# A change to a kernel

A Trainium2 kernel in raw Bass. Each change is traced through the code before it is run; then its result is given, and at the end why.

## The inputs

From the reference program:

~~~python
D_MODEL = 1024
BATCH = 1
SEQ = 512
DEPTH = 2
CHUNK = 64
N_A_LAYERS = DEPTH // 2
N_B_LAYERS = DEPTH - N_A_LAYERS
RWKV_HEAD = 64
RWKV_HEADS = D_MODEL // RWKV_HEAD
DECAY_LORA = 64
A_LORA = 64
GATE_LORA = 160
LNX_EPS = 64e-5
DA_HEAD_DIM = 64
DA_HEADS = D_MODEL // (2 * DA_HEAD_DIM)
DA_V_DIM = 2 * DA_HEAD_DIM
ROPE_DIM = DA_HEAD_DIM // 4
ROPE_THETA = 500000.0
Q_BLOCK = 128
SUBLN_EPS = 1e-5
D_FF = ((8 * D_MODEL + 3 * 256 - 1) // (3 * 256)) * 256
NORM_EPS = 1e-6
MIX_WIDTH = D_MODEL
BRANCH = MIX_WIDTH // 2
GLA_HEADS = 4
GLA_DK = BRANCH // 2 // GLA_HEADS
GLA_DV = BRANCH // GLA_HEADS
GLA_RANK = 16
GLA_TAU = 16.0
GLA_CHUNK = 64
SGU_GROUPS = 4
SGU_CHUNK = 128
SGU_CH = BRANCH // SGU_GROUPS
RET_HEADS = 4
RET_DK = BRANCH // 2 // RET_HEADS
RET_DV = BRANCH // RET_HEADS
RET_CHUNK = 128
ROPE_BASE = 10000.0
POOL_WINDOWS = (2, 4, 8, 16)
POOL_CH = BRANCH // len(POOL_WINDOWS)
DN_ALPHA = (2 * DEPTH) ** 0.25
DN_BETA = (8 * DEPTH) ** -0.25
LN_EPS = 1e-5
def setup_inputs(seed=0):
    out = dict(first_inputs(seed))
    for name, value in second_inputs(seed + 1).items():
        if name != "x":
            out[name + "_2"] = value
    return out
def setup_inputs(seed=0):
    import zlib
    import numpy as np
    out = dict(_drawn_inputs(seed))
    spreads = {}
    factors = {'rw_w1': 3.249,
     'rw_w2': 3.244,
     'rw_lnx_w': 3.751,
     'kv_g': 3.315,
     'k_norm_g': 5.156,
     'da_q_norm_g': 4.976,
     'da_lam_q2': 3.169,
     'da_subln_g': 5.336,
     'l0_b_a_2': 8.0,
     'l0_gla_norm_g_2': 3.67,
     'l0_sgu_ln_g_2': 8.0,
     'l0_sgu_ln_b_2': 31.238,
     'l0_b_s_2': 3.28,
     'l1_ret_norm_g_2': 3.806,
     'l1_pool_scale_2': 8.0,
     'l1_ln_b_2': 2.806}
    for name, (base, spread) in spreads.items():
        noise = np.random.default_rng([zlib.crc32(name.encode()), seed]).standard_normal(out[name].shape)
        drawn = base * np.exp(spread * noise) if base else spread * noise
        out[name] = __import__('jax').numpy.asarray(drawn.astype(out[name].dtype))
    for name, factor in factors.items():
        out[name] = (out[name] * factor).astype(out[name].dtype)
    return out
~~~

## The kernel

This version passes the check below. Parts that the changes do not touch are left out, as marked.

~~~python
from contextlib import ExitStack
import numpy as np
import concourse.bass as bass
from concourse import mybir
F32 = mybir.dt.float32
F32R = mybir.dt.float32r
BF16 = mybir.dt.bfloat16
I32 = mybir.dt.int32
ALU = mybir.AluOpType
ACT = mybir.ActivationFunctionType
AX = mybir.AxisListType
P = 128
S = 512
D = 1024
KT = D // P
# ... lines 16 to 19 left out
CH = 64
# ... lines 21 to 29 left out
CORE_MASKS = ("incl", "strict", "four_t", "four_n", "eye", "lv2", "lv3", "lv4", "lv5")
CST_PARTS = ("ident", "ones", "blkmean", "allmean", "sel64", "sel128", "rot1", "rot2", "incl", "causal", "blk")
# ... lines 32 to 37 left out
def host_constants():
# ... lines 39 to 44 left out
    put("ident", np.eye(P))
# ... lines 46 to 67 left out
    put("incl", same & up)
# ... lines 69 to 193 left out
        self.before = {}
        self.user = {}
    def add(self, key, banks, eng):
        banks = (banks,) if isinstance(banks, int) else tuple(banks)
        self.n[eng] += 1
        self.info[key] = (banks, eng, len(self.order), self.n[eng])
        self.before[key] = [self.user[b] for b in banks if b in self.user]
        for b in banks:
            self.user[b] = ("job", key)
        self.order.append(key)
# ... lines 204 to 228 left out
          42: (("rrb", 0), ("rrb", 1)), 43: (("rrb", 2), ("rrb", 3))}
for _t in range(TT):
    for _at, _what in ((3, ("ks", _t + 1)), (4, ("gu", 2 * _t)), (5, ("gu", 2 * _t + 1)), (6, ("go", 2 * _t)),
                       (7, ("go", 2 * _t + 1))):
        if _what != ("ks", TT):
            EVEN_AT[5 * _t + _at] = (_what,)
    for _at, _what in ((10, ("ks", _t + 1)), (11, ("ru", _t)), (13, ("ro", _t))):
        if _what != ("ks", TT):
            ODD_AT[5 * _t + _at] = (_what,)
    EVEN_AT[23 + _t] = (("smean", _t),)
    EVEN_AT[27 + _t] = (("sq", _t),)
    ODD_AT[29 + _t] = (("rmean", _t),)
    ODD_AT[33 + _t] = (("pool", _t), ("sq", _t))
UNITS = ((0, 0), (1, 1), (0, 1), (1, 0))
NLV = 5
def tt_half(lv, q, r):
# ... lines 245 to 256 stand in the diff
            mine[f"{kind}{lv}"] = [(kind, tt, lv, 0), (kind, tt, lv, 1)]
# ... lines 258 to 264 stand in the diff
            out += [("bt", tt)]
        elif name in chain and tt:
            out += chain[name]
        elif name in mine and t:
            out += mine[name]
    return out
def make_jobs():
    j = Jobs()
    for k in range(KT):
        j.add(("xt", k), 4 + k % 2, "A")
    j.add(("rms", 0), 6, "A")
    j.add(("pv",), 7, "A")
    for n in ("a1", "w1", "a2", "w2", "k", "r", "g1", "v"):
        j.step(n)
    j.add(("ksq",), 4, "A")
    for k in range(KT):
        j.add(("kinv", k), 6 + k % 2, "D")
    low, high, third, fourth = (0, 1), (2, 3), (4, 5), (6, 7)
    for tt in range(TT + 1):
        for what, n, *lv in core_slots(tt):
            if what == "B" and n == KT:
                j.add(("bonus",), 5, "A")
            elif what == "AtX":
                j.add(("AtX", n), low, "D")
            elif what == "An":
                j.add(("An", n), high, "D")
            elif what == "At":
                j.add(("At", n), fourth, "D")
            elif what == "G":
                j.add(("G", n, *lv), high if lv[1] else low, "D")
# ... lines 295 to 303 stand in the diff
                j.add(("X", n), 4, "D")
            elif what == "U":
                j.add(("U", n), fourth, "A")
            elif what == "YS":
                j.add(("S", n), 4, "D")
                j.add(("Y", n), 5, "A")
    for k in range(KT):
        j.add(("gmean", k), 6 + k % 2, "D")
    j.add(("gvar",), 5, "A")
    for k in range(KT):
        j.add(("grstd", k), 4, "D")
        j.add(("vT", k), 5, "D")
        j.add(("bb", k), 6, "A")
        if k % 2:
            s = PL.first["g2"] + k // 2
            pr = (2 * (s % 2), 2 * (s % 2) + 1)
            j.before[("step", s)] = [j.user[b] for b in pr if b in j.user]
# ... lines 321 to 366 left out
        for what, i in EVEN_AT.get(n, ()):
# ... lines 368 to 389 left out
        for what, i in ODD_AT.get(n, ()):
# ... lines 391 to 427 left out
def build(nc, t, out):
    JB = make_jobs()
    ctx = ExitStack()
    with ctx:
# ... lines 432 to 434 left out
        def size(shape, dt):
            n = 2 if dt == BF16 else 4
            for s in shape[1:]:
                n *= s
            return (n + 31) // 32 * 32
        def at(name, shape, dt, offset):
            assert offset + size(shape, dt) <= end, (name, offset + size(shape, dt) - end)
            return nc.alloc_sbuf_tensor_at(name, shape, dt, offset=offset)
        def sb(name, shape, dt=F32):
            r = at(name, shape, dt, top[0])
            top[0] += size(shape, dt)
# ... lines 446 to 464 left out
        X_lo = sb("X_lo", [P, KT, S], F32R)
        arena = top[0]
        def here(offset):
            spot = [offset]
            def alloc(name, shape, dt=F32):
                r = at(name, shape, dt, spot[0])
                spot[0] += size(shape, dt)
                return r
            alloc.spot = spot
            return alloc
        a_ = here(arena)
        xtok = a_("xtok", [P, TT, D])
        prow = [a_("prow0", [P, P]), a_("prow1", [NROWS_B, P])]
        heads_f = a_("heads_f", [16, D])
        lamr = a_("lamr", [1, 256])
        lamp = a_("lamp", [1, 128])
# ... lines 481 to 490 stand in the diff
        kn_lo = here(sgf_at)("kn_lo", [16, S], F32R)
        kn_hi = here(sgf_at + size([P, S], F32))("kn_hi", [16, S], F32R)
        keep = a_("keep", [P, S])
        pchunk = a_("pchunk", [P, KT, NCH])
        mid_hi = a_("mid_hi", [P, S], F32R)
        mid_lo = a_("mid_lo", [P, S], F32R)
        midf_at = a_.spot[0]
        midf = a_("midf", [P, S])
        lvl = here(midf_at)("lvl", [P, len(CORE_MASKS), CH])
        xs = here(midf_at + size([P, len(CORE_MASKS), CH], F32))("xs", [P, KT, CH])
        Ti = here(midf_at - 2 * size([P, S], F32))("Ti", [P, 2, 2, 4, CH])
        b_ = here(midf_at - 2 * size([P, S], F32))
        grow = [b_("grow0", [P, S]), b_("grow1", [P, S])]
        mixk = [rt, here(midf_at + size([P, len(CORE_MASKS), CH], F32))("mixk", [P, S])]
        b_ = here(x_at + size([P, KT, S], F32))
        btok = b_("btok", [P, D])
        ktok = b_("ktok", [P, D])
        state = [b_(f"state{i}", [P, KT, CH]) for i in range(2)]
        us = b_("us", [P, 2, KT, CH])
        b_ = here(w_at)
        TT2 = [b_(f"TT{i}", [P, 2, 2, 2, 4, CH]) for i in range(2)]
        Gs = b_("Gs", [P, 2, KT, CH])
        Rb = b_("Rb", [P, 2, KT, CH])
        Rk = b_("Rk", [P, 2, KT, CH])
        AV = b_("AV", [P, 2, KT, CH])
        b_ = here(raw_at)
        At = b_("At", [P, 2, KT, CH])
        Lm = [b_(f"Lm{i}", [P, 2, KT, CH]) for i in range(2)]
        Ak = b_("Ak", [P, 2, KT, CH])
        b_ = here(arena + size([P, KT, S + 1], F32))
        sg_hi = b_("sg_hi", [P, 2, S], F32R)
        sg_lo = b_("sg_lo", [P, 2, S], F32R)
        gn_hi = b_("gn_hi", [16, S], F32R)
        gn_lo = b_("gn_lo", [16, S], F32R)
        bon_hi = b_("bon_hi", [16, S], F32R)
        bon_lo = b_("bon_lo", [16, S], F32R)
        b_ = here(arena + size([P, KT, S + 1], F32) + 2 * size([P, KT, S], F32))
        pt8 = b_("pt8", [P, 8, S])
        a_ = here(arena)
        hb_hi = a_("hb_hi", [P, FT, S], F32R)
        hb_lo = a_("hb_lo", [P, FT, S], F32R)
        sgate = a_("sgate", [P, 2, S])
        a_ = here(arena)
        ak = a_("ak", [P, KT, S])
        aq = a_("aq", [P, KT, S])
        av = a_("av", [P, TT, D])
        oT = a_("oT", [P, KT, S])
        rope = a_("rope", [P, 2, S])
        Pb = a_("Pb", [P, 6, S])
        PTs = a_("PTs", [P, 2, S])
        tq2 = a_("tq2", [P, 2, S])
        rth = a_("rth", [16, S])
        n_hi = a_("n_hi", [16, S], F32R)
        n_lo = a_("n_lo", [16, S], F32R)
        a_ = here(arena)
        mix = a_("mix", [P, KT, S])
        eqk = a_("eqk", [P, 4, S])
# ... lines 548 to 553 left out
        svt = here(a_.spot[0])("svt", [P, 2, S])
# ... lines 555 to 563 left out
        even_end = a_.spot[0]
        b_ = here((end - 5 * size([P, S], F32)) // 32 * 32)
        kt2 = b_("kt2", [P, 2, 256])
        posi = here(b_.spot[0])("posi", [P, S], I32)
        sT = b_("sT", [P, 2, S])
        est = [b_(f"est{i}", [P, 4, P]) for i in range(2)]
        assert even_end <= (end - 5 * size([P, S], F32)) // 32 * 32, (even_end - end) / 2048
        a_ = here(arena)
# ... lines 572 to 578 left out
        csn = here(a_.spot[0])("csn", [P, 2, S])
# ... lines 580 to 587 left out
        assert a_.spot[0] <= (end - 5 * size([P, S], F32)) // 32 * 32, (a_.spot[0] - end) / 2048
        a_ = here(arena)
        ost = a_("ost", [P, TT, D])
        psum = ctx.enter_context(nc.psum_tensor("psum", [P, 8, S], F32))
# ... lines 592 to 602 left out
        job_done = sem("job_done")
        job_a, job_d = sem("job_a"), sem("job_d")
# ... lines 605 to 651 left out
        def job_banks(key):
            return JB.info[key][0]
        def wait_done(eng, key):
            eng.wait_ge(job_done, JB.info[key][2] + 1)
        def wait_job(eng, key):
            _, who, _, n = JB.info[key]
            eng.wait_ge(job_a if who == "A" else job_d, n)
# ... lines 659 to 673 left out
        def c_(name, n=P, o=0):
            return cst[:, CST[name] + o:CST[name] + o + n]
# ... lines 676 to 681 left out
        def halves(h):
            return slice(64 * h, 64 * h + 64)
        def blocks(ap):
            return ap.rearrange("p b (k c) -> p (b k) c", c=CH)
        def whole(tile):
            return tile[:, :, :, :].rearrange("p b k c -> p (b k) c")
        def mask(name, n=2 * KT):
            at_ = CORE_MASKS.index(name)
            return lvl[:, at_:at_ + 1, :].to_broadcast([P, n, CH])
# ... lines 691 to 824 left out
        def _(pool):
# ... lines 826 to 855 left out
            for i in range(1, 4):
                low(PL.first_slot["k"] + i)
                for k in range(4 * i - 4, min(4 * i, KT)):
                    pool.wait_ge(w_sum, k + 1)
                    pool.tensor_tensor(u0[:, k, :], rf[:, k, :], u0[:, k, :], ALU.subtract).then_inc(w_before, 1)
# ... lines 861 to 867 left out
            for tt in range(TT):
                wait_job(pool, ("AtX", tt))
                for g in range(2):
                    for slot in range(2):
                        part = TT2[1][:, g, slot, 1, :, :]
                        pool.tensor_tensor(part, part, mask("eye", 4), ALU.add).then_inc(f_ready, 1)
                pool.wait_ge(at_copied, tt + 1)
                for lv in range(2, NLV + 1):
# ... lines 876 to 879 left out
                    pool.tensor_tensor(whole(Lm[(lv + 1) % 2]), whole(At), mask(f"lv{lv}"),
# ... lines 881 to 918 left out
        def _(act):
# ... lines 920 to 1069 left out
            def with_second(k):
                if k < 4:
                    sigmoids("a2", af, "rw_a0", k)
                else:
                    sigmoids("w2", u0, "rw_w0", k - 4)
            def key_tile(k):
                act.activation(sgf[:, k % 2, :], kf[:, k, :], ACT.Square, scale=pcol("rw_k_k", k)).then_inc(sq_k, 1)
                act.wait_ge(w_before, k + 1)
                act.activation(u0[:, k, :], u0[:, k, :], ACT.Exp, scale=-EXPW).then_inc(w_exp, 1)
                if k >= 2:
                    act.wait_ge(key_d, 5 * (k - 2) + 5)
                act.activation(mixk[k % 2][:, :], af[:, k, :], ACT.Identity, bias=oka[:, k:k + 1],
                               scale=pcol("rw_k_a", k)).then_inc(k_gain, 1)
                act.activation(pchunk[:, k, :], rf[:, k, CH - 1:S:CH], ACT.Exp, scale=-EXPW)
                act.activation(grow[k % 2][:, :], rf[:, k, :], ACT.Exp, scale=EXPW).then_inc(k_grow, 1)
                act.wait_ge(k_grow, k + 1)
                act.activation(rf[:, k, :], rf[:, k, :], ACT.Exp, scale=-EXPW).then_inc(r_decay, 1)
# ... lines 1087 to 1095 left out
            for i in range(4):
# ... lines 1097 to 1101 left out
                for m in range(2):
                    last = act.activation(kf[:, 2 * i + m, :], bank(step_banks(s)[m]), ACT.Copy)
# ... lines 1104 to 1136 left out
            for tt in range(TT + 1):
                for what, n, *lv in core_slots(tt):
# ... lines 1139 to 1141 left out
                    elif what == "At":
# ... lines 1143 to 1145 left out
                        act.activation(whole(At), blocks(psum[:, 6:8, :]), ACT.Copy).then_inc(at_copied, 1)
                    elif what == "T":
# ... lines 1148 to 1150 left out
                        if lv[0] < NLV:
                            act.activation(TT2[(lv[0] + 1) % 2][:, lv[1], :, :, :, :].rearrange("p b t k c -> p (b t k) c"),
                                           blocks(psum[:, b:b + 2, :]), ACT.Copy).then_inc(job_a, 1)
# ... lines 1154 to 1156 left out
                    elif what in ("bt", "kt"):
# ... lines 1158 to 1163 left out
                    elif what == "AV":
                        key = ("AV", n)
# ... lines 1166 to 1169 left out
                        act.activation(whole(AV), blocks(psum[:, b:b + 2, :]), ACT.Copy).then_inc(job_a, 1)
                    elif what == "U":
                        key = ("U", n)
                        wait_done(act, key)
                        h = halves(1 - n % 2)
                        act.activation(us[h, :, :, :].rearrange("p b k c -> p (b k) c"), blocks(psum[h, 6:8, :]),
                                       ACT.Copy).then_inc(job_a, 1)
                    elif what == "YS":
                        key = ("Y", n)
                        wait_done(act, key)
                        act.activation(rf[:, :, CH * n:CH * n + CH],
# ... lines 1181 to 1187 left out
            for k in range(KT):
# ... lines 1189 to 1191 left out
                act.activation(pt8[:, k % 2, :], rf[:, k, :], ACT.Square).then_inc(gn_q, 1)
# ... lines 1193 to 1197 left out
            for k in range(KT):
# ... lines 1199 to 1201 left out
                act.activation(pt8[:, 2 + k % 2, :], rf[:, k, :], ACT.Identity, bias=pcol("rw_lnx_b", k),
# ... lines 1203 to 1390 left out
        def _(dve):
# ... lines 1392 to 1450 left out
            def new_state(old, new, key):
                b = bank(job_banks(key)[0]).rearrange("p (h c) -> p h c", h=4)
                for half in range(2):
                    own = c_("blk")[:, 64 * half:64 * half + 1]
# ... lines 1455 to 1459 left out
                ins.then_inc(job_d, 1)
            def layer_norm(n):
# ... lines 1462 to 1470 left out
                dve.tensor_scalar(rt[:, :], bank(job_banks(("lm", n))[0]), 1.0 / D, None, ALU.mult).then_inc(job_d, 1)
# ... lines 1472 to 1519 left out
            def keys(k):
                wait_step(dve, PL.first["k"] + k // 2)
                dve.wait_ge(w_exp, k + 1)
                for to in (u0, af):
                    if to is af:
                        dve.wait_ge(k_gain, k + 1)
                    dve.scalar_tensor_tensor(out=to[:, k, :], in0=kf[:, k, :], scalar=pcol("rw_k_k", k),
# ... lines 1527 to 1529 left out
                dve.tensor_tensor(kf[:, k, :], kf[:, k, :], mixk[k % 2][:, :], ALU.mult).then_inc(key_d, 1)
                dve.wait_ge(k_grow, k + 1)
                dve.tensor_tensor(af[:, k, :], af[:, k, :], grow[k % 2][:, :], ALU.mult).then_inc(key_d, 1)
                dve.wait_ge(key_d, 5 * k + 3)
                dve.tensor_tensor(kf[:, k, :], kf[:, k, :], grow[k % 2][:, :], ALU.mult).then_inc(key_d, 1)
            def key_norm(k):
# ... lines 1536 to 1539 left out
                dve.scalar_tensor_tensor(out=u0[:, k, :], in0=u0[:, k, :], scalar=-1.0, in1=b, op0=ALU.mult,
                                         op1=ALU.mult)
                dve.tensor_tensor(af[:, k, :], af[:, k, :], b, ALU.mult).then_inc(job_d, 1)
            def receptance(i):
# ... lines 1544 to 1546 left out
                for m in range(2):
                    ins = dve.tensor_tensor(rf[:, 2 * i + m, :], rf[:, 2 * i + m, :], bank(step_banks(s)[m]), ALU.mult)
# ... lines 1549 to 1561 left out
            for k in range(KT):
                wait_step(dve, PL.first["w2"] + k // 2)
                dve.tensor_tensor_scan(rf[:, k, :], keep[:, :], u0[:, k, :], 0.0, ALU.mult, ALU.add).then_inc(w_sum, 1)
# ... lines 1565 to 1589 left out
            for tt in range(TT + 1):
                for what, n, *lv in core_slots(tt):
                    if what == "B" and n < KT:
                        if n >= 2:
                            dve.wait_ge(bon_pe, n - 1)
                        dve.scalar_tensor_tensor(out=xf[:, n % 2, :], in0=rf[:, n, :], scalar=pcol("rw_r_k", n),
                                                 in1=kf[:, n, :], op0=ALU.mult, op1=ALU.mult).then_inc(bon_d, 1)
                    elif what in ("AtX", "An"):
# ... lines 1598 to 1601 left out
                        for g in range(2):
                            ins = dve.tensor_tensor(TT2[1][:, g, :, kind, :, :], split_k(psum[:, b:b + 2, :], g),
                                                    lvl[:, None, CORE_MASKS.index("four_t" if kind else "four_n"),
                                                        None, :].to_broadcast([P, 2, 4, CH]), ALU.mult)
                        ins.then_inc(job_d, 1)
                    elif what == "At":
                        key = ("At", n)
                        wait_done(dve, key)
                        dve.tensor_tensor(whole(Lm[0]), blocks(psum[:, 6:8, :]), mask("four_t"), ALU.mult
                                          ).then_inc(job_d, 1)
                    elif what == "G":
                        key = ("G", n, *lv)
                        wait_done(dve, key)
                        b = job_banks(key)[0]
                        dve.tensor_tensor(Gs[:, :, 4 * lv[1]:4 * lv[1] + 4, :], split_k(psum[:, b:b + 2, :], 0),
                                          lvl[:, None, CORE_MASKS.index("eye"), None, :].to_broadcast([P, 2, 4, CH]),
                                          ALU.add).then_inc(job_d, 1)
# ... lines 1619 to 1632 stand in the diff
                        wait_done(dve, key)
                        wait_job(dve, ("AV", n // 2))
                        dve.tensor_tensor(xs[:, :, :], bank(job_banks(key)[0]).rearrange("p (k c) -> p k c", c=CH),
                                          AV[:, n % 2, :, :], ALU.add).then_inc(job_d, 1)
                    elif what == "YS":
                        key = ("S", n)
                        wait_done(dve, ("Y", n))
                        old, new = state[n % 2], state[(n + 1) % 2]
                        dve.tensor_tensor(new[:, :, :], bank(job_banks(key)[0]).rearrange("p (k c) -> p k c", c=CH),
                                          old[:, :, :], ALU.add).then_inc(job_d, 1)
                        wait_job(dve, key)
                        dve.tensor_tensor(new[:, :, :], new[:, :, :], pchunk[:, :, n:n + 1].to_broadcast([P, KT, CH]),
                                          ALU.mult).then_inc(s_new, 1)
            dve.wait_ge(sg_h, 1)
            dve.tensor_tensor(sg_lo[:, 0, :], sgf[:, 0, :], sg_hi[:, 0, :].bitcast(F32), ALU.subtract)
            dve.tensor_tensor(sg_lo[96:128, 1, :], sgf[96:128, 1, :], sg_hi[96:128, 1, :].bitcast(F32), ALU.subtract)
            dve.tensor_tensor(bon_lo[:, :], rt[0:16, :], bon_hi[:, :].bitcast(F32), ALU.subtract).then_inc(sg_l, 1)
            for k in range(KT):
                key = ("gmean", k)
                wait_done(dve, key)
                dve.tensor_tensor(rf[:, k, :], rf[:, k, :], bank(job_banks(key)[0]),
                                  ALU.subtract).then_inc(job_d, 1)
# ... lines 1655 to 1659 left out
            for k in range(KT):
                key = ("grstd", k)
                wait_done(dve, key)
                dve.tensor_tensor(rf[:, k, :], rf[:, k, :], bank(job_banks(key)[0]),
                                  ALU.mult).then_inc(job_d, 1)
# ... lines 1665 to 1667 left out
                dve.tensor_tensor(pt8[:, 4 + k % 2, :], pt8[:, 4 + k % 2, :], bank(job_banks(key)[0]),
                                  ALU.mult).then_inc(job_d, 1)
# ... lines 1670 to 1703 left out
            dve.tensor_copy(col[:, 24:28], bank(job_banks(("rtT",))[0], TT)).then_inc(job_d, 1)
            wait_job(dve, ("rtT",))
            dve.wait_ge(rope_in, 16)
            def att_part(n_, w, src, g, n):
                for what, k in ATT_AT.get(n, ()):
# ... lines 1709 to 1715 left out
                    elif what == "hinv":
                        wait_done(dve, key)
                        dve.scalar_tensor_tensor(out=src[:, k, :], in0=src[:, k, :], scalar=pcol(g),
                                                 in1=bank(job_banks(key)[0]), op0=ALU.mult,
                                                 op1=ALU.mult).then_inc(job_d, 1)
# ... lines 1721 to 1723 left out
            def rotate(n_, src, key, k):
                link(dve.tensor_tensor(tq2[:, 0, :], src[:, k, :], rope[:, 0, :], ALU.mult))
                wait_done(dve, key)
                dve.tensor_tensor(tq2[:, 1, :], bank(job_banks(key)[0]), rope[:, 1, :], ALU.mult).then_inc(job_d, 1)
# ... lines 1728 to 1760 left out
            for k in range(KT):
                key = ("oinv", k)
                wait_done(dve, key)
                dve.scalar_tensor_tensor(out=oT[:, k, :], in0=oT[:, k, :], scalar=col[:, 12:13],
                                         in1=bank(job_banks(key)[0]), op0=ALU.mult, op1=ALU.mult).then_inc(job_d, 1)
# ... lines 1766 to 1776 left out
            for m in range(2):
# ... lines 1778 to 1780 left out
                dve.tensor_scalar(gw[:, 2 + m, :], bank(job_banks(key)[0]), pcol("l0_b_a_2", m), 0.0, ALU.add,
                                  ALU.min).then_inc(job_d, 1)
# ... lines 1783 to 1793 left out
            def even_part(n):
                for what, i in EVEN_AT.get(n, ()):
# ... lines 1796 to 1799 left out
                    if what == "ks":
# ... lines 1801 to 1804 left out
                        for half in range(2):
                            ins = dve.tensor_tensor(
                                sT[:, i % 2, 256 * half:256 * half + 256].rearrange("p (h c) -> p h c", h=2),
                                bank(job_banks(key)[half], 256).rearrange("p (h c) -> p h c", h=2),
                                c_("incl")[:, None, :].to_broadcast([P, 2, P]), ALU.mult)
                        ins.then_inc(job_d, 1)
# ... lines 1811 to 1821 left out
                    elif what == "smean":
                        dve.tensor_tensor(esv[:, i, :], esv[:, i, :], ps, ALU.subtract).then_inc(job_d, 1)
# ... lines 1824 to 1829 left out
                    elif what == "wsT":
                        key = ("wsT",)
                        wait_done(dve, key)
                        dve.tensor_tensor(wsT[:, :, :], bank(job_banks(key)[0]).rearrange("p (g c) -> p g c", g=4),
                                          c_("causal")[:, None, :].to_broadcast([P, 4, P]), ALU.mult
                                          ).then_inc(job_d, 1)
                    elif what == "gorb":
                        dve.scalar_tensor_tensor(out=mix[:, i, :], in0=mix[:, i, :],
                                                 scalar=pcol("l0_gla_norm_g_2", i), in1=ps, op0=ALU.mult,
                                                 op1=ALU.mult).then_inc(job_d, 1)
                    elif what == "srb":
                        dve.scalar_tensor_tensor(out=esv[:, i, :], in0=esv[:, i, :],
                                                 scalar=pcol("l0_sgu_ln_g_2", i), in1=ps, op0=ALU.mult,
                                                 op1=ALU.mult).then_inc(job_d, 1)
# ... lines 1844 to 1846 left out
                    elif what == "sg":
                        dve.wait_ge(gate_p, i + 1)
                        dve.tensor_tensor(mix[:, 4 + i, :], mix[:, 4 + i, :], ps, ALU.mult).then_inc(job_d, 1)
# ... lines 1850 to 1874 left out
            def odd_part(n):
                for what, i in ODD_AT.get(n, ()):
# ... lines 1877 to 1880 left out
                    if what == "rt":
                        dve.tensor_tensor(orw[:, 1, :], ps, csn[:, 1, :], ALU.mult).then_inc(job_d, 1)
# ... lines 1883 to 1890 left out
                    elif what == "ks":
# ... lines 1892 to 1895 left out
                        dve.tensor_tensor(kt2[:, i % 2, :].rearrange("p (h c) -> p h c", h=4),
                                          bank(job_banks(key)[0], 256).rearrange("p (h c) -> p h c", h=4),
                                          cst[:, C_WST:C_WST + 4][:, :, None].to_broadcast([P, 4, HN]),
                                          ALU.mult).then_inc(job_d, 1)
# ... lines 1900 to 1905 left out
                        ins.then_inc(job_d, 1)
# ... lines 1907 to 1930 left out
                    elif what == "pool":
                        wait_product(dve, "ogd")
                        dve.scalar_tensor_tensor(out=omix[:, 4 + i, :], in0=ps, scalar=pcol("l1_pool_scale_2", i),
                                                 in1=ogd[:, i, :], op0=ALU.mult, op1=ALU.mult).then_inc(job_d, 1)
                    elif what == "rmean":
                        dve.tensor_tensor(omix[:, i, :], omix[:, i, :], ps, ALU.subtract).then_inc(job_d, 1)
                    elif what == "inv":
                        head_inverse(("rvar",), 8, on_hi, on_lo)
                    elif what == "rrb":
                        dve.scalar_tensor_tensor(out=omix[:, i, :], in0=omix[:, i, :],
                                                 scalar=pcol("l1_ret_norm_g_2", i), in1=ps, op0=ALU.mult,
                                                 op1=ALU.mult).then_inc(job_d, 1)
# ... lines 1943 to 1951 left out
            for i in range(2):
                for tt in range(1, TT, 2):
                    key = ("out", tt, i)
                    wait_done(dve, key)
                    dve.tensor_copy(ost[:, tt, S * i:S * i + S], bank(job_banks(key)[0])).then_inc(job_d, 1)
        @block.tensor
        def _(pe):
            order = [0]
            def begin(key):
                assert JB.order[order[0]] == key, (JB.order[order[0]], key)
                order[0] += 1
                wait_banks(pe, key)
                return job_banks(key)[0]
# ... lines 1965 to 2027 left out
            def norm_sum(i):
                begin(("rms", i))
                for k in range(KT):
                    pe.wait_ge(sq_ready, 8 * i + k + 1)
                    ins = pe.matmul(bank(6), c_("ones"), square_buffer(i)[:, k % 2, :], start=k == 0, stop=k == KT - 1)
                    ins.then_inc(sq_used if k < KT - 1 else job_done, 1)
            def head_sum(key, n, at, sel):
                b = begin(key)
                for k in range(n):
                    pe.wait_ge(hn_a, at + k + 1)
                    pe.matmul(psum[0:16, b, :], c_(sel, 16, 16 * k), xf[:, k % 2, :], start=k == 0,
                              stop=k == n - 1).then_inc(hn_pe if k < n - 1 else job_done, 1)
            pe.wait_ge(cst_in, 16)
            for k in range(KT):
                pe.wait_ge(x_in[k // 2], 16)
                b = begin(("xt", k))
                for tt in range(TT):
                    ins = pe.transpose(psum[:, b, P * tt:P * tt + P], xtok[:, tt, P * k:P * k + P], c_("ident"))
# ... lines 2046 to 2049 left out
            pe.transpose(psum[:, b, 0:P], prow[0][:, :], c_("ident"))
            pe.transpose(psum[:, b, P:P + NROWS_B], prow[1][:, :], cst[0:NROWS_B, CST["ident"]:CST["ident"] + NROWS_B]
                         ).then_inc(job_done, 1)
            def beside(name, i):
                def part(k):
                    key = (name, i, k)
                    if key in HEAD_SUM_AT:
# ... lines 2057 to 2062 left out
                        pe.matmul(psum[0:16, 4, :], c_("sel64", 16, 16 * n), sgf[:, n % 2, :], start=n == 0,
# ... lines 2064 to 2094 left out
            def product64(out, left, right, units=UNITS, ks=range(KT)):
                for k in ks:
                    for q, r in units:
                        ins = pe.matmul(out(q, r, k), left(q, r, k), right(q, r, k), start=True, stop=True,
                                        skip_group_check=True)
                return ins
            def tok(tt, r):
                return slice(P * tt + CH * r, P * tt + CH * r + CH)
            def pairs(key, tt, left, right, half):
                b = begin((key, tt))
                product64(lambda q, r, k: psum[halves(half(q, r)), b + q, CH * k:CH * k + CH],
                          lambda q, r, k: left[halves(q), k, tok(tt, r)],
                          lambda q, r, k: right[halves(q), k, tok(tt, r)]).then_inc(job_done, 1)
            for tt in range(TT + 1):
                for what, n, *lv in core_slots(tt):
                    if what == "B" and n:
                        if n == 1:
                            wait_banks(pe, ("bonus",))
                        elif n == KT:
                            order[0] += 1
                        pe.wait_ge(bon_d, n)
                        pe.matmul(psum[0:16, 5, :], c_("sel64", 16, 16 * (n - 1)), xf[:, (n - 1) % 2, :],
                                  start=n == 1, stop=n == KT).then_inc(bon_pe if n < KT else job_done, 1)
                    elif what == "AtX":
                        pairs("AtX", n, af, u0, lambda q, r: q ^ r)
                    elif what == "An":
                        pairs("An", n, u0, af, lambda q, r: r)
# ... lines 2122 to 2132 stand in the diff
                            wait_job(pe, ("An", n))
                            wait_job(pe, ("At", n))
                        else:
                            pe.wait_ge(level_ready, (NLV - 1) * n + lv - 1)
                            wait_job(pe, ("T", n, lv - 1, g))
                        b = begin(("G", n, lv, g))
                        left, inv = Lm[(lv + 1) % 2], inverse(lv, g, 0)
                        product64(lambda q, r, k: psum[halves(tt_half(lv, q, r)), b + r, CH * k:CH * k + CH],
                                  lambda q, r, k: left[halves(r), q, 4 * g + k, :],
                                  lambda q, r, k: inv[halves(r), tt_slot(lv, q, r), k, :],
                                  ks=range(4)).then_inc(job_done, 1)
                    elif what == "T":
                        lv, g = lv
                        wait_job(pe, ("G", n, lv, g))
                        if lv == 1:
                            pe.wait_ge(f_ready, 4 * n + 2 * g + 2)
                        b = begin(("T", n, lv, g))
                        inv = inverse(lv, g, 1)
                        if lv < NLV:
                            product64(lambda q, r, k: psum[halves(r), b + tt_half(lv, q, r), CH * k:CH * k + CH],
                                      lambda q, r, k: inv[halves(tt_half(lv, q, r)), tt_slot(lv, q, r), k, :],
                                      lambda q, r, k: Gs[halves(tt_half(lv, q, r)), r, 4 * g + k, :], ks=range(4))
                        at_ = 4 if lv < NLV else 0
                        product64(lambda q, r, k: psum[halves(tt_half(lv + 1, q, r)), b + tt_half(lv, q, r),
                                                       CH * (at_ + k):CH * (at_ + k) + CH],
                                  lambda q, r, k: Gs[halves(tt_half(lv, q, r)), r, 4 * g + k, :],
                                  lambda q, r, k: inv[halves(tt_half(lv, q, r)), tt_slot(lv, q, r), k, :],
                                  ks=range(4)).then_inc(job_done, 1)
                    elif what == "AV":
                        wait_job(pe, ("Ak", n))
                        wait_product(pe, "v")
                        b = begin(("AV", n))
                        product64(lambda q, r, k: psum[halves(q), b + r, CH * k:CH * k + CH],
                                  lambda q, r, k: Ak[halves(r), q, k, :],
                                  lambda q, r, k: vt[halves(r), n, CH * (2 * k + q):CH * (2 * k + q) + CH]
                                  ).then_inc(job_done, 1)
                    elif what == "kt":
                        b = begin(("kt", n))
                        for j in range(KT):
                            ins = pe.transpose(psum[:, b + j // 4, P * (j % 4):P * (j % 4) + P],
                                               kf[:, j, P * n:P * n + P], c_("ident"))
                        ins.then_inc(job_done, 1)
                    elif what == "bt":
                        if n < TT:
                            pe.wait_ge(at_copied, n + 1)
# ... lines 2178 to 2186 stand in the diff
                        if n:
                            pe.wait_ge(s_new, n)
                        b = begin(("X", n))
                        wait_banks(pe, ("Y", n))
                        y = job_banks(("Y", n))[0]
                        def read(q, k):
                            pe.matmul(psum[halves(q), y, CH * k:CH * k + CH], old[halves(q), k, :], rf[halves(q), k, ck],
                                      start=k == 0, stop=False, skip_group_check=True)
                        def give(q, k):
                            return pe.matmul(psum[halves(q), b, CH * k:CH * k + CH], u0[halves(q), k, ck],
                                             old[halves(q), k, :], start=True, stop=True, skip_group_check=True)
                        for k in range(KT):
                            read(0, k)
                            give(1, k)
                        for k in range(KT):
                            read(1, k)
                            ins = give(0, k)
                        ins.then_inc(job_done, 1)
                    elif what == "U":
                        wait_job(pe, ("X", n))
                        if n % 2 == 0:
                            wait_job(pe, ("T", n // 2, NLV, 0))
                            wait_job(pe, ("T", n // 2, NLV, 1))
                            if n // 2 + 1 < TT:
                                pe.wait_ge(at_copied, n // 2 + 2)
                        b = begin(("U", n))
                        r = n % 2
                        product64(lambda q, r, k: psum[halves(1 - r), b + q, CH * k:CH * k + CH],
                                  lambda q, r, k: Ti[halves(q), k // 4, tt_slot(NLV + 1, q, r), k % 4, :],
                                  lambda q, r, k: xs[halves(q), k, :], units=((0, r), (1, r))).then_inc(job_done, 1)
                    elif what in ("SY", "YS"):
                        hv, hu = halves(n % 2), halves(1 - n % 2)
# ... lines 2219 to 2225 stand in the diff
                            pe.wait_ge(sy_done, n + 1)
                            order[0] += 2
                        st, y = job_banks(("S", n))[0], job_banks(("Y", n))[0]
                        for k in range(KT):
                            for q in range(2):
                                c, ck = slice(CH * (2 * k + q), CH * (2 * k + q) + CH), slice(CH * k, CH * k + CH)
                                v, u = vt[hv, n // 2, c], us[hu, q, k, :]
                                if what == "SY":
                                    pe.matmul(psum[halves(q), y, ck], v, Rk[hv, q, k, :],
                                              start=False, stop=False, skip_group_check=True)
                                    ins = pe.matmul(psum[halves(q), st, ck], btok[hu, c], u,
                                                    start=k == 0, stop=False, skip_group_check=True)
                                else:
                                    pe.matmul(psum[halves(q), st, ck], ktok[hv, c], v,
                                              start=False, stop=True, skip_group_check=True)
                                    ins = pe.matmul(psum[halves(q), y, ck], u, Rb[hu, q, k, :],
                                                    start=False, stop=True, skip_group_check=True)
# ... lines 2243 to 2246 left out
            def gvar(k):
# ... lines 2248 to 2250 left out
                pe.matmul(psum[0:16, 5, :], c_("sel64", 16, 16 * k), pt8[:, k % 2, :], start=k == 0,
                          stop=k == KT - 1).then_inc(gn_pe if k < KT - 1 else job_done, 1)
            wait_job(pe, ("Y", NCH - 1))
            for k in range(KT):
                b = begin(("gmean", k))
                pe.matmul(bank(b), c_("blkmean"), rf[:, k, :], start=True, stop=True).then_inc(job_done, 1)
# ... lines 2257 to 2262 left out
            for k in range(KT):
# ... lines 2264 to 2266 left out
                for tt in range(TT):
                    ins = pe.transpose(psum[:, b, P * tt:P * tt + P], vt[:, tt, P * k:P * k + P], c_("ident"))
# ... lines 2269 to 2299 left out
            def att_part(w, src, n):
                for what, k in ATT_AT.get(n, ()):
                    at = 8 * "qk".index(w)
                    if what == "sq":
# ... lines 2304 to 2308 left out
                        pe.matmul(psum[0:16, job_banks(("hsq", w))[0], :], c_("sel64", 16, 16 * k),
# ... lines 2310 to 2315 left out
                    elif what == "rot":
                        wait_job(pe, ("hinv", w, k))
                        b = begin(("rot", w, k))
                        pe.matmul(bank(b), c_("rot1"), src[:, k, :], start=True, stop=True).then_inc(job_done, 1)
# ... lines 2320 to 2334 left out
            def values(i):
# ... lines 2336 to 2341 left out
                for kt in range(tq + 1):
                    ins = pe.matmul(psum[:, b, P * tq:P * tq + P], av[:, kt, P * hd:P * hd + P],
                                    PTs[:, i % 2, P * kt:P * kt + P], start=kt == 0, stop=kt == tq)
# ... lines 2345 to 2350 left out
            for i in range(n_i):
# ... lines 2352 to 2357 left out
                for kt in range(i % TT + 1):
                    ins = pe.transpose(psum[:, b, P * kt:P * kt + P], Pb[:, 2 * (i % 3), P * kt:P * kt + P],
                                       c_("ident"))
# ... lines 2361 to 2380 left out
            def keys_and_scores(name, tt, qk):
                tk = slice(P * tt, P * tt + P)
                b = begin((name + "kt", tt))
                for m in range(2):
                    ins = pe.transpose(psum[:, b, P * m:P * m + P], qk[:, 2 + m, tk], c_("ident"))
# ... lines 2386 to 2399 left out
            def outputs(key, tt, tok, state_, q, v):
                b = begin(key)
                n = tok.stop - tok.start
                for h in range(4):
                    o = psum[:, b, n * h:n * h + n]
                    pe.matmul(o, state_[:, h, :], q[:, h // 2, P * tt + tok.start:P * tt + tok.stop], start=True,
                              stop=False)
                    at = P * HEAD_SLOT[h]
                    ins = pe.matmul(o, v[:, tt, P * h:P * h + P], sT[:, tt % 2, at + tok.start:at + tok.stop],
                                    start=False, stop=True)
                ins.then_inc(job_done, 1)
            def even_part(n):
                for what, i in EVEN_AT.get(n, ()):
# ... lines 2413 to 2422 left out
                    elif what == "smean":
                        b = begin(("smean", i))
                        pe.matmul(bank(b), c_("allmean"), esv[:, i, :], start=True, stop=True).then_inc(job_done, 1)
                    elif what == "sq":
# ... lines 2427 to 2429 left out
                        for q, key in enumerate((("gosq",), ("svar",))):
                            pe.wait_ge(hn_a, 24 + 2 * i + q + 1)
                            pe.matmul(psum[0:16, job_banks(key)[0], :], c_("sel128", 16, 16 * i), xf[:, q, :],
# ... lines 2433 to 2435 left out
                    elif what == "wsT":
                        b = begin(("wsT",))
                        for g in range(4):
                            ins = pe.transpose(psum[:, b, P * g:P * g + P], ws[:, g, :], c_("ident"))
# ... lines 2440 to 2444 left out
                    elif what == "svT":
                        pe.wait_ge(sv_ready, i + 1)
                        b = begin(("svT", i))
                        for tt in range(TT):
                            ins = pe.transpose(psum[:, b, P * tt:P * tt + P], esv[:, i, P * tt:P * tt + P],
                                               c_("ident"))
# ... lines 2451 to 2464 left out
            def layer_norm(n):
                name = ("eo", "oo")[n]
                def sum_pair(i):
                    wait_step(pe, PL.first[name] + i)
                    for k in (2 * i, 2 * i + 1):
                        ins = pe.matmul(bank(job_banks(("lm", n))[0]), c_("ones"), x[:, k, :], start=k == 0,
# ... lines 2471 to 2483 left out
                for k in range(KT):
                    pe.wait_ge(sq_ready, 8 * (4 + n) + k + 1)
                    pe.matmul(bank(b), c_("ones"), xf[:, k % 2, :], start=k == 0, stop=k == KT - 1
# ... lines 2487 to 2492 left out
            def odd_part(n):
                for what, i in ODD_AT.get(n, ()):
                    if what == "rt":
                        wait_product(pe, "ok")
                        b = begin(("rt", i))
                        pe.matmul(bank(b), c_("rot2"), oqk[:, i, :], start=True, stop=True).then_inc(job_done, 1)
# ... lines 2499 to 2513 left out
                    elif what == "rmean":
                        wait_job(pe, ("ro", TT - 1))
                        b = begin(("rmean", i))
                        pe.matmul(bank(b), c_("allmean"), omix[:, i, :], start=True, stop=True
                                  ).then_inc(job_done, 1)
                    elif what == "sq":
# ... lines 2520 to 2524 left out
                        pe.matmul(psum[0:16, job_banks(("rvar",))[0], :], c_("sel128", 16, 16 * i),
# ... lines 2526 to 2535 left out
            for i in range(2):
                for tt in range(TT):
# ... lines 2538 to 2540 left out
                    for j in range(4):
                        ins = pe.transpose(psum[:, b, P * j:P * j + P], x[:, 4 * i + j, P * tt:P * tt + P], c_("ident"))
# ... lines 2543 to 2569 left out
~~~

## The check

Each version is built for the chip and then run in the instruction-level simulator with its race detector on. The run must end, and the outputs must be finite and agree with the reference within bounds. A version can fail by a data race, a semaphore race, a deadlock, NaN or inf, wrong values, a read of memory that it has not written, or a refusal by the build. The simulator fills memory that was never written with NaN and refuses most reads of bytes that still belong to an earlier tile.

## Change 1, to the kernel above

~~~diff
--- before.py
+++ after.py
@@ -245,12 +245,12 @@
     return q ^ r if lv % 2 else q
 def tt_slot(lv, q, r):
     return q if lv == 1 else tt_half(lv - 1, q, r)
-BONUS_AFTER = ("G1", "T1", "G2", "T2", "G3", "T3", "G4", "T4", "G5")
+BONUS_AFTER = ("G1", "T1", "G2", "T2", "G3", "T3", "G4", "T4", "Ak")
 def core_slots(tt):
     t, c = tt < TT, 2 * (tt - 1)
     mine = {
         "start": [("AtX", tt), ("An", tt), ("At", tt)],
-        "Ak": [("Ak", tt)], "AV": [("AV", tt)], "Rb": [("Rb", tt)], "Rk": [("Rk", tt)], "kt": [("kt", tt)],
+        "Ak": [("Ak", tt)], "AV": [("AV", tt)], "Rb": [("Rb", tt)], "kt": [("kt", tt)],
     }
     for lv in range(1, NLV + 1):
         for kind in "GT":
@@ -258,7 +258,7 @@
     chain = {f"{kind}{i}": [(kind, c + i)] for kind in ("X", "U", "SY", "YS") for i in range(2)}
     out = []
     for name in ("start", "X0", "G1", "U0", "T1", "SY0", "G2", "YS0", "T2", "bt", "G3", "X1", "T3", "U1", "G4", "SY1",
-                 "T4", "YS1", "Ak", "G5", "Rb", "T5", "AV", "Rk", "kt"):
+                 "T4", "YS1", "Ak", "G5", "Rb", "T5", "AV", "kt"):
         if not tt and name in BONUS_AFTER:
             out += [("B", BONUS_AFTER.index(name))]
         if name == "bt":
@@ -295,9 +295,9 @@
             elif what == "T":
                 j.add(("T", n, *lv), high if lv[1] else low, "A")
             elif what == "Ak":
-                j.add(("Ak", n), fourth, "D")
-            elif what in ("Rb", "Rk"):
-                j.add((what, n), third, "D")
+                j.add(("Ak", n), third + fourth, "D")
+            elif what == "Rb":
+                j.add(("Rb", n), third, "D")
             elif what in ("AV", "kt", "bt"):
                 j.add((what, n), fourth, "A")
             elif what == "X":
@@ -481,10 +481,8 @@
         a_ = here(arena)
         h_sb = a_("h_sb", [P, KT, S + 1])
         kf = a_("kf", [P, KT, S])
-        raf = here(a_.spot[0])("raf", [P, 2 * KT, S])
-        rf = a_("rf", [P, KT, S])
-        af = a_("af", [P, KT, S])
-        u0 = a_("u0", [P, KT, S])
+        ura = a_("ura", [P, 3, KT, S])
+        u0, rf, af = ura[:, 0, :, :], ura[:, 1, :, :], ura[:, 2, :, :]
         vt = here(arena)("vt", [P, TT, D])
         sgf_at = a_.spot[0]
         sgf = a_("sgf", [P, 2, S])
@@ -1619,14 +1617,14 @@
                     elif what == "Ak":
                         key = ("Ak", n)
                         wait_done(dve, key)
-                        b = job_banks(key)[0]
-                        dve.tensor_tensor(whole(Ak), blocks(psum[:, b:b + 2, :]), mask("strict"), ALU.mult
-                                          ).then_inc(job_d, 1)
-                    elif what in ("Rb", "Rk"):
+                        both = psum[:, 4:8, :].rearrange("p b (k a c) -> p (b k) a c", a=2, c=CH)
+                        dve.tensor_tensor(whole(Ak), both[:, :, 0, :], mask("strict"), ALU.mult)
+                        dve.tensor_tensor(whole(Rk), both[:, :, 1, :], mask("incl"), ALU.mult).then_inc(job_d, 1)
+                    elif what == "Rb":
                         key = (what, n)
                         wait_done(dve, key)
                         b = job_banks(key)[0]
-                        dve.tensor_tensor(whole(Rb if what == "Rb" else Rk), blocks(psum[:, b:b + 2, :]), mask("incl"),
+                        dve.tensor_tensor(whole(Rb), blocks(psum[:, b:b + 2, :]), mask("incl"),
                                           ALU.mult).then_inc(job_d, 1)
                     elif what == "X":
                         key = ("X", n)
@@ -2122,11 +2120,13 @@
                     elif what == "At":
                         pairs("At", n, af, u0, lambda q, r: r)
                     elif what == "Ak":
-                        pairs("Ak", n, kf, u0, lambda q, r: r)
+                        b = begin(("Ak", n))
+                        product64(lambda q, r, k: psum[halves(r), b + 2 * q + k // 4,
+                                                       P * (k % 4):P * (k % 4) + P].rearrange("p (a c) -> p a c", a=2),
+                                  lambda q, r, k: kf[halves(q), k, tok(n, r)],
+                                  lambda q, r, k: ura[halves(q), 0:2, k, tok(n, r)]).then_inc(job_done, 1)
                     elif what == "Rb":
                         pairs("Rb", n, af, rf, lambda q, r: 1 - r)
-                    elif what == "Rk":
-                        pairs("Rk", n, kf, rf, lambda q, r: r)
                     elif what == "G":
                         lv, g = lv
                         if lv == 1:
@@ -2178,9 +2178,9 @@
                         b = begin(("bt", n))
                         m = P if n < TT else CH
                         for j in range(KT):
-                            at_ = KT * S + S * j + P * n - CH
+                            at_ = 2 * KT * S + S * j + P * n - CH
                             ins = pe.transpose(psum[0:m, b + j // 4, P * (j % 4):P * (j % 4) + P],
-                                               raf[:, :, :].rearrange("p k s -> p (k s)")[:, at_:at_ + m], c_("ident"))
+                                               ura[:, :, :, :].rearrange("p a k s -> p (a k s)")[:, at_:at_ + m], c_("ident"))
                         ins.then_inc(job_done, 1)
                     elif what == "X":
                         old, ck = state[n % 2], slice(CH * n, CH * n + CH)
@@ -2219,7 +2219,7 @@
                         if what == "SY":
                             wait_job(pe, ("bt", (n + 1) // 2))
                             wait_job(pe, ("kt", n // 2))
-                            wait_job(pe, ("Rk", n // 2))
+                            wait_job(pe, ("Ak", n // 2))
                             wait_job(pe, ("U", n))
                             wait_banks(pe, ("S", n))
                         else:
~~~

### Trace

1. Hunks in order.
- BONUS_AFTER: the ninth entry becomes "Ak"; this moves the last bonus slot (PSUM bank 5).
- core_slots: ("Rk", tt) and the "Rk" name leave the schedule.
- make_jobs: Ak claims `third + fourth` = banks 4 to 7, engine D; Rk's job goes.
- Buffers: `ura` [P, 3, KT, S] replaces raf, rf, af, u0; the order becomes u0, rf, af.
- DVE: one Ak branch writes both Ak and Rk; Rb stands alone.
- PE: Ak multiplies kf by `ura[halves(q), 0:2, k, tok(n, r)]` into 128-column slots of banks 4 to 7; Rk's product goes.
- bt: its base becomes 2*KT*S.
- SY waits on ("Ak", n // 2) in place of Rk.

2. Bonus order. With tt=0 the slots before G1, T1, ..., T4, Ak give B 0 to 8, and `n == KT` at 8 adds the bonus job. Is it added before Ak takes bank 5? The slot is appended before `out += mine[name]`, so bonus comes first in JB.order. Ak's `before` then lists the bonus for bank 5, and `begin(("Ak", n))` waits on it. The PE handles n=1..8, starting at n == 1 and stopping at n == KT. Rb, which also uses banks 4 and 5, follows Ak. No cycle arises: the bonus waits only on bon_d from DVE, whose "B" branch for 0..7 precedes Ak in the same order.

3. Ak product, by hand. q=0, r=0, k=0: bank 4, columns 0:128, viewed as a=2, c=64. k=3: bank 4, columns 384:512; k=4: bank 5, columns 0:128. q=1, k=7: bank 7, columns 384:512. The moving operand has two runs of 64, u0 then rf, because ura index 0 is u0 and 1 is rf. Its partitions come from dim 0 alone, with the later dims staying inside the row. Each output sits inside one bank, 128 fp32 wide. Each group is one start-and-stop matmul on its own columns, so a later start that clears the written bits of the bank spoils no open sum.

4. Does DVE read it in the same layout? `psum[:, 4:8, :]` as "p (b k) a c" gives row 4*b + k', with b = 2q + k//4; that is 8q + k, the row order of `whole(Ak)` and `whole(Rk)`. Steps are 512 per bank and 128 per slot, so b and k merge. The masks are "strict" for a=0 (u0) and "incl" for a=1 (rf), as before. There is one PSUM input and one SBUF input, which is legal. The job increment sits on the second instruction, while AV waits ("Ak", n) and reads Ak from the first; the Vector queue is in order, and the second increment follows.

5. Is Rk overwritten too early? It is now written in the Ak slot. SY1 of the previous pair reads Rk, and its slot is earlier on PE than Ak. DVE waits until ("Ak", n) is done, and job_done counts in PE order. MATMULs complete in program order per the Trainium skill's tensor-engine page, so SY1's reads are over. YS1 (S on bank 4, Y on bank 5) also precedes Ak, and the bank claims order their evacuation. New Rk readers, SY at n = 2tt, run in the next trip and wait ("Ak", n // 2). This closes.

6. bt addresses. For n=0, j=0: at_ = 2*KT*S - 64, the last 64 columns of rf[7], which lies before af as it did in raf. For n=1: af j=0, columns 64:192. For n=4, j=7, m=64: 2*KT*S + 7*512 + 448 up to +512, the end of af. In bounds. At n=0 the extra 64 columns are written data in rf or the previous af tile.

7. Space. Three tiles of 16384 bytes give 49152 both ways, all multiples of 32; sgf_at does not move. The question left is which fixed overlay assumed the old order of rf, af, u0.

8. Overlays that start from arena. vt lies in h_sb. sg_hi, sg_lo, gn and bon start at `arena + size([P, KT, S + 1], F32)`: 4+4+2+2+2+2 KiB = 16 KiB, all inside kf, unmoved. The next is `b_ = here(arena + size([P, KT, S + 1], F32) + 2 * size([P, KT, S], F32))` with `pt8 = b_("pt8", [P, 8, S])`. h_sb is 16416 bytes, a multiple of 32, so the offset from arena is 16416 + 32768 = 49184.
Old layout: kf at 16416, rf at 32800, af at 49184, u0 at 65568. pt8 covered af, dead by then.
New layout: kf at 16416, u0 at 32800, rf at 49184, af at 65568. pt8 [P, 8, 512] is 16384 bytes and now covers rf exactly: pt8[:, j, :] is rf[:, j, :].

9. Is rf still live when pt8 is written? The group norm holds Y in rf. DVE: `rf[:, k, :] = rf[:, k, :] - gmean`; then ACT: `act.activation(pt8[:, k % 2, :], rf[:, k, :], ACT.Square)`. k=0 squares rf[0] in place. k=1 squares rf[1] in place. k=2 writes rf[2]² over rf[0]; k=7 writes rf[7]² over rf[1]. The gvar matmul still reads the right squares, so the variance is right and finite. Afterwards rf[0] holds rf[6]² and rf[1] holds rf[7]².

10. Second loop. DVE `rf[:, k, :]` times grstd reads the ruined rf[0] and rf[1]; ACT's Identity writes `pt8[:, 2 + k % 2, :]`, hence rf[2] and rf[3], at k=0 and 1, before DVE normalises them at k=2 and 3. DVE also multiplies in `pt8[:, 4 + k % 2, :]`, that is rf[4] and rf[5]. So head channels 0 to 5, that is the 128-channel tiles rf[0] to rf[5], carry foreign data into the gated output. The values stay finite: squares and products of finite numbers, with rstd correct.

11. Could a race come before the wrong numbers? In the first loop ACT overwrites rf[k % 2], whose last other user is the gmean subtraction of the same k or earlier; the printed lines suggest ACT follows it, though its waits are left out. In the second loop, ACT's pt8[2] at k=0 and DVE's rf[2] at k=2 share bytes. The consumer of pt8[2] and its waits are left out; if it is DVE, and DVE's vT step waits on ACT's bb copy, the two are ordered through that chain. A race there is possible but not shown.

12. Weighing. The merged Ak/Rk product, the bonus move and bt close. The reordering of u0, rf and af leaves pt8's hard-coded offset on rf while rf is live. The ruined group norm input is certain on every schedule, and nothing there yields NaN. The forecast is finite wrong values, with a race on the shared bytes as the less certain alternative.

Verdict before the run: it gives wrong values (chance of passing: 3 in 100).

### Result

The version read memory that it had not written, or went out of bounds.

~~~text
RuntimeError: Attempt to read data for sbuf tensor ura_74 (id: 31) accessed memory that's potentially conflicting with
  - pt8_111 (line 442, 
~~~

## Trying a fix

Steps 8 and 9 found this fault. The printed line of the message names ura_74 as the tensor read and pt8_111 as the owner of the bytes; line 442 stands beside pt8_111, and the rest is cut. Offset 49184 from arena is now rf inside ura.

~~~diff
--- before.py
+++ after.py
@@ -523,5 +523,5 @@
         bon_hi = b_("bon_hi", [16, S], F32R)
         bon_lo = b_("bon_lo", [16, S], F32R)
-        b_ = here(arena + size([P, KT, S + 1], F32) + 2 * size([P, KT, S], F32))
+        b_ = here(arena + size([P, KT, S + 1], F32) + 3 * size([P, KT, S], F32))
         pt8 = b_("pt8", [P, 8, S])
         a_ = here(arena)
~~~

With three tiles skipped, pt8 starts at 16416 + 49152 = 65568, where af now lies, and its 16384 bytes end at sgf_at. It again covers the buffer it covered before the change, so its waits serve the same reuse and rf stays intact. No bytes are added to the layout. The remaining risk is an overlay in a left-out line or wrong values that the refused read hid; both look small. Chance of passing: 90 in 100.

The patched version passed the check.

The run confirms that moving `pt8` by one tile cures the fault within the check; the patched version was not run on a chip. It adds no wait, takes no space and gives up no part of the change: the joint Ak/Rk product, the bonus slot and the order u0, rf, af all stay. The pass does not show which instruction made the refused read, and it bears on the left-out lines only as far as this check reaches.

## Why change 1 failed

The deciding rule is the check's printed one: most reads of bytes that still belong to an earlier tile are refused, whatever value they hold. Before the change, the same literal offset fell on af, which the group norm no longer needs, while rf lay one tile lower. The number 2 in that line stood for the old order, and nothing tied it to the names. A chip would be harmed too (not run): the squares would replace rf[0] and rf[1] before the grstd multiply.

The trace in hindsight. Steps 8 and 9 found the overlap with correct addresses; step 12 went wrong. It forecast "finite wrong values" by treating the overwrite as plain memory, and did not apply the check's printed sentence on bytes that belong to an earlier tile. `ura` and `pt8` are separate allocations, so a later read of rf meets that rule before any output is compared. No step put this question, though step 10 quoted such a read.

Step 10 also says ACT writes rf[2] and rf[3] "before DVE normalises them". No printed line orders those two, but "head channels 0 to 5" does not need that order. ACT's own order puts its k=0 and k=1 writes before it reads rf[2] and rf[3], so only an overlap in time of ACT's write with DVE's multiply is left open there. DVE's own order puts its products in rf[4] and rf[5] before it normalises them at k=4 and 5. Step 11's possible race on rf bytes goes away in the patched version, where `pt8` no longer overlaps rf. Step 11 also names the gmean subtraction as the last other user of rf[k % 2] in the first loop. From k=2 on, the gvar matmul at k-2 has read those same bytes as `pt8[:, k % 2, :]` after it.

Step 2 says that the bonus "waits only on bon_d". The printed PE code also calls `wait_banks(pe, ("bonus",))` at n == 1. That wait is on jobs added earlier, so the step's conclusion that no cycle arises stands.

To carry over. When a change reorders tiles in a hand-laid arena, recompute each overlay given by a numeric offset, and check that nothing still needs the contents of the tile now under it once the overlay is written, and that the tile's last use is ordered before that write. If such a read comes after the write, this checker can stop with an ownership conflict, as here, before any values are compared.
